# Two-layer trunk with gated recurrence, spatial gating, memory attention and feed-forward

A Trainium2 kernel in Tile, and a series of changes to it. Each change is traced through the code, then its result is given.

The kernel keeps activations as 128-partition tiles for two halves of 512 tokens and streams weight units in the fixed sequence `order`, each split into a high and a low float32r part in five-slot tags `wh` and `wl`. Each product with a weight block takes three matmuls into a PSUM bank; ScalarE and VectorE evacuate, normalize and gate the results, and GpSimd adds squares for the norms. Every RMS norm over the `D` features squares its input tiles in `Sum`, adds them into `self.acc`, and multiplies by `ones_d` on TensorE to get the mean over the features. The normalized tiles `acts[0]` and `acts[1]` are `split` into pairs in `hp`, tag `h`, 32 slots, and stay live while the units of that stage read them. Order comes from the tracked reads and writes of each tile and from slots that are handed out per tag in write order.

## The inputs

The reference program's inputs, by name, type and shape:

~~~text
x: float32 [1, 1024, 1024]
mem: float32 [1, 256, 1024]
mix_norm: float32 [2, 1024]
mem_norm: float32 [2, 1024]
w_mem_kv: float32 [2, 1024, 512]
w_out: float32 [2, 1024, 1024]
hg_w_in: float32 [1, 1024, 3328]
hg_lb: float32 [3, 768]
hg_onorm: float32 [1, 768]
gm_w_in: float32 [1, 1024, 1792]
gm_ln_g: float32 [1, 768]
gm_ln_b: float32 [1, 768]
gm_ws: float32 [1, 6, 128, 128]
gm_bs: float32 [1, 6, 128]
ffn_norm: float32 [2, 1024]
w_ffn_in: float32 [2, 1024, 5632]
w_ffn_out: float32 [2, 2816, 1024]
final_norm: float32 [1024]
~~~

## The kernel

This version passes the check below.

~~~python
from contextlib import ExitStack
import numpy as np
import concourse.bass as bass
import concourse.tile as tile
from concourse import mybir
from concourse._compat import with_exitstack
F32 = mybir.dt.float32
F32R = mybir.dt.float32r
U8 = mybir.dt.uint8
AF = mybir.ActivationFunctionType
ALU = mybir.AluOpType
AX = mybir.AxisListType
P = 128
D = 1024
S = 1024
HALF = 512
KB = D // P
D_TOK = 768
D_MEM = 256
HEADS = 6
M = 256
F_BLOCKS = 22
D_FF = F_BLOCKS * P
EPS = 1e-6
LEVELS = 7
MAIN_AHEAD = 2
LN_EXP_SET = 6
MEM_TAGS = [
    [("f", 4), ("q", 4)] * 4,
    [("k", 2), ("sc", 2), ("g", 2), ("pts", 2)] * 2,
]
C_MIX, C_MEMN, C_FFN, C_FIN, C_ON, C_LNG, C_LNB, C_LB = 0, 16, 32, 48, 56, 62, 68, 74
N_COLS = 92
U_KV = [0, 4]
U_V0 = 8
U_HEAD = 14
U_QM = [32, 40]
U_V1 = 34
U_U = 42
U_WO = [48, 56]
U_FI = [64, 130]
U_FO = [108, 174]
N_UNITS = 196
@with_exitstack
def trunk(ctx: ExitStack, tc: tile.TileContext, xT, memT, wu, cols, wT, bs, ident_in, out):
    nc = tc.nc
    const = ctx.enter_context(tc.tile_pool(name="const", bufs=1))
    xp = ctx.enter_context(tc.tile_pool(name="xp", bufs=16))
    hp = ctx.enter_context(tc.tile_pool(name="hp", bufs=32))
    wp = ctx.enter_context(tc.tile_pool(name="wp", bufs=1))
    nrm = ctx.enter_context(tc.tile_pool(name="nrm", bufs=2))
    ps_mm = ctx.enter_context(tc.tile_pool(name="ps_mm", bufs=4, space=bass.MemoryType.PSUM))
    ps_sm = ctx.enter_context(tc.tile_pool(name="ps_sm", bufs=4, space=bass.MemoryType.PSUM))
    dram = ctx.enter_context(tc.tile_pool(name="dram", bufs=1, space=bass.MemoryType.DRAM))
    def mm_ps():
        return ps_mm.tile([P, HALF], F32, name="mm", tag="mm")
    def sm_ps():
        return ps_sm.tile([P, HALF], F32, name="sm", tag="sm")
    cl = const.tile([P, N_COLS], F32, name="cl")
    nc.sync.dma_start(out=cl, in_=cols)
    mk = const.tile([P, LEVELS - 1, 256], U8, name="mk")
    ones_d = const.tile([P, P], F32, name="ones_d")
    nc.vector.memset(ones_d, 1.0 / D)
    ones_v = const.tile([P, P], F32, name="ones_v")
    nc.vector.memset(ones_v, 1.0 / P)
    gn = const.tile([P, C_LNG], F32, name="gn")
    nc.vector.tensor_scalar(gn, cl[:, :C_LNG], -0.5, None, op0=ALU.mult)
    def gain(c):
        return gn[:, c : c + 1]
    order = []
    order += [U_QM[0], U_QM[0] + 1, U_V0, U_V0 + 1]
    order += [U_KV[0] + i for i in range(4)] + [U_KV[1] + i for i in range(4)]
    for h in range(HEADS):
        if h in (2, 4):
            order += [U_V0 + h, U_V0 + h + 1]
        order += [U_HEAD + 3 * h, U_HEAD + 3 * h + 1]
    order += [U_HEAD + 3 * h + 2 for h in range(HEADS)]
    order += [U_WO[0] + i for i in range(8)]
    def ffn_order(layer):
        r = []
        for g in range(11):
            u = [U_FI[layer] + 2 * f + i for f in (2 * g, 2 * g + 1) for i in range(2)]
            if g == 0:
                r += u
            elif g < 10:
                r += u[:2] + [U_FO[layer] + 2 * g - 2, U_FO[layer] + 2 * g - 1] + u[2:]
            else:
                r += u + [U_FO[layer] + i for i in range(18, 22)]
        return r
    order += ffn_order(0)
    order += [U_V1 + i for i in range(6)] + [U_QM[1], U_QM[1] + 1] + [U_U + i for i in range(6)]
    order += [U_WO[1] + i for i in range(8)]
    order += ffn_order(1)
    ready = {}
    state = {"n": 0, "fetched": 0}
    raws = {}
    def fetch_unit():
        u = order[state["fetched"]]
        state["fetched"] += 1
        raws[u] = wp.tile([P, 1024], F32, name="raw", tag="raw", bufs=2)
        nc.sync.dma_start(out=raws[u], in_=wu[u])
    def load_unit():
        u = order[state["n"]]
        state["n"] += 1
        if u not in raws:
            fetch_unit()
        raw = raws.pop(u)
        wh = wp.tile([P, 1024], F32R, name="wh", tag="wh", bufs=5)
        nc.scalar.copy(wh, raw)
        wl = wp.tile([P, 1024], F32R, name="wl", tag="wl", bufs=5)
        nc.vector.tensor_tensor(wl, raw, wh.bitcast(F32), op=ALU.subtract)
        ready[u] = (wh, wl)
    def unit(u):
        while u not in ready:
            load_unit()
        for _ in range(MAIN_AHEAD):
            at = order.index(u) + MAIN_AHEAD
            if state["n"] <= at and state["n"] < len(order):
                load_unit()
        return ready[u]
    def split(src, name="h"):
        hi = hp.tile([P, HALF], F32R, name=name, tag="h")
        nc.scalar.copy(hi, src)
        lo = hp.tile([P, HALF], F32R, name=name, tag="h")
        nc.vector.tensor_tensor(lo, src, hi.bitcast(F32), op=ALU.subtract)
        return hi, lo
    def mm3(ps, a, b, first, last):
        (ah, al), (bh, bl) = a, b
        nc.tensor.matmul(ps, ah, bh, start=first, stop=False)
        nc.tensor.matmul(ps, ah, bl, start=False, stop=False)
        nc.tensor.matmul(ps, al, bh, start=False, stop=last)
    def cut(pair, sl):
        return pair[0][:, sl], pair[1][:, sl]
    def fm_unit(u, acts, kbs=range(KB), split_kb=None):
        w = unit(u)
        ps = mm_ps()
        kbs = list(kbs)
        for i, kb in enumerate(kbs):
            mm3(ps, cut(w, slice(kb * P, (kb + 1) * P)), acts[kb], i == 0, i == len(kbs) - 1)
        return ps
    def load_log_tables():
        nc.scalar.add_instruction(
            mybir.InstLoadActFuncSet(name=nc.get_next_instruction_name(), act_func_set_id=LN_EXP_SET, ins=[], outs=[])
        )
    class Sum:
        def __init__(self, adder=None, n=HALF, reload=True):
            self.acc, self.tail, self.adder, self.n, self.reload = None, None, adder or nc.gpsimd, n, reload
        def add(self, src, last=False):
            sq = nrm.tile([P, HALF], F32, name="sq", tag="sq" if self.acc is not None else "acc")[:, : self.n]
            square = nc.scalar.activation(sq, src, AF.Square)
            self.square = square if self.reload else None
            if self.acc is None:
                self.acc = sq
            elif last:
                self.tail = sq
            else:
                self.adder.tensor_tensor(self.acc, self.acc, sq, op=ALU.add)
        def rstd(self):
            ps = sm_ps()[:, : self.n]
            nc.tensor.matmul(ps, ones_d, self.acc, start=True, stop=self.tail is None)
            if self.tail is not None:
                nc.tensor.matmul(ps, ones_d, self.tail, start=False, stop=True)
            return rsqrt(ps, self.square, self.n)
    def rsqrt(ps, after, n=HALF):
        r = nrm.tile([P, HALF], F32, name="r", tag="r")[:, :n]
        a = nrm.tile([P, HALF], F32, name="a", tag="a")[:, :n]
        nc.vector.tensor_scalar(a, ps, EPS, None, op0=ALU.add)
        if after is not None:
            with tc.issue_after(after.ins):
                load_log_tables()
        nc.scalar.activation(r, a, AF.Ln)
        nc.scalar.activation(r, r, AF.Exp, scale=-0.5)
        nc.vector.tensor_tensor(a, a, r, op=ALU.mult)
        nc.vector.tensor_tensor(a, a, r, op=ALU.mult)
        nc.vector.scalar_tensor_tensor(r, a, -3.0, r, op0=ALU.add, op1=ALU.mult)
        return r
    def normed(xt, r, col):
        res = []
        for kb in range(KB):
            hf = nrm.tile([P, HALF], F32, name="hf", tag="hf")
            nc.vector.scalar_tensor_tensor(hf, xt[kb], gain(col + kb), r, op0=ALU.mult, op1=ALU.mult)
            res.append(split(hf))
        return res
    load_log_tables()
    xin = [[], []]
    def load_x(half):
        for kb in range(KB):
            t = xp.tile([P, HALF], F32, name="xin", tag="x")
            nc.sync.dma_start(out=t, in_=xT[kb, half])
            xin[half].append(t)
    load_x(0)
    fetch_unit()
    fetch_unit()
    load_x(1)
    ident = const.tile([P, P], F32, name="ident")
    nc.sync.dma_start(out=ident, in_=ident_in)
    acts = [None, None]
    def norm_in(half):
        s = Sum(nc.gpsimd if half else nc.vector, reload=False)
        for kb in range(KB):
            s.add(xin[half][kb])
        acts[half] = normed(xin[half], s.rstd(), C_MIX)
    norm_in(0)
    def together(*chains):
        chains = list(chains)
        while chains:
            chains = [c for c in chains if next(c, chains) is not chains]
    def attention(layer, pool, qm, b, half, into):
        both = [[], []]
        for tp in range(2):
            for j in range(2):
                hd = slice(j * 64, j * 64 + 64)
                ps = sm_ps()
                for i in range(2):
                    t = 2 * tp + i
                    nc.tensor.matmul(
                        ps[:, i * M : (i + 1) * M], qm[hd, t * P : (t + 1) * P], kT[layer][hd, b, :], start=True, stop=True
                    )
                st = pool.tile([P, 8], F32, name="st", tag="st", bufs=4)
                nc.vector.tensor_reduce(st[:, 0:2], ps.rearrange("p (i m) -> p i m", i=2), axis=AX.X, op=ALU.max)
                nc.vector.tensor_scalar(st[:, 2:4], st[:, 0:2], -0.125, None, op0=ALU.mult)
                pr = pool.tile([P, 2, M], F32, name="pr", tag="pr", bufs=4)
                for i in range(2):
                    nc.scalar.activation(
                        pr[:, i, :], ps[:, i * M : (i + 1) * M], AF.Exp, bias=st[:, 2 + i : 3 + i], scale=0.125,
                        accum_out=st[:, 4 + i : 5 + i],
                    )
                nc.vector.reciprocal(st[:, 6:8], st[:, 4:6])
                for i in range(2):
                    nc.vector.tensor_scalar(pr[:, i, :], pr[:, i, :], st[:, 6 + i : 7 + i], None, op0=ALU.mult)
                both[j].append(pr)
                yield
        po = sm_ps()
        for mb in range(2):
            for j in range(2):
                pt = sm_ps()
                for t in range(4):
                    nc.tensor.transpose(
                        pt[:, t * P : (t + 1) * P], both[j][t // 2][:, t % 2, mb * P : (mb + 1) * P], ident
                    )
                pts = pool.tile([P, HALF], F32, name="pts", tag="pts", bufs=2)
                nc.scalar.copy(pts, pt)
                nc.tensor.matmul(
                    po[j * 64 : j * 64 + 64, :], vm[layer][:, mb, b * P + j * 64 : b * P + j * 64 + 64], pts,
                    start=(mb == 0), stop=(mb == 1),
                )
                yield
        o = xp.tile([P, HALF], F32, name="mo", tag="x")
        nc.scalar.copy(o, po)
        into[half][6 + b] = o
    def out_proj(layer, heads, x_old, k_order):
        hs = [[None] * KB, [None] * KB]
        for half in range(2):
            for kb in k_order:
                hs[half][kb] = split(heads[half][kb])
        xn = [[None] * KB, [None] * KB]
        sums = [Sum(), Sum()]
        acts = [None, None]
        LAG = 3
        seq = [(i, 0) for i in range(LAG)]
        for i in range(KB):
            seq.append((i, 1))
            if i + LAG < KB:
                seq.append((i + LAG, 0))
        a_last = seq.index((KB - 1, 0))
        for n, (d, half) in enumerate(seq):
            t = xp.tile([P, HALF], F32, name="xn", tag="x")
            tc.keep_in_program_order(nc.sync.dma_start(out=t, in_=x_old[d, half]))
            ps = fm_unit(U_WO[layer] + d, hs[half], k_order)
            nc.vector.tensor_tensor(t, ps, t, op=ALU.add)
            xn[half][d] = t
            sums[half].add(t)
            if n == a_last or n == len(seq) - 1:
                acts[half] = normed(xn[half], sums[half].rstd(), C_FFN + layer * KB)
        return xn, acts
    def ffn(layer, pool, xn, acts, done):
        hid = {}
        def f_in(f, half):
            pg = fm_unit(U_FI[layer] + 2 * f, acts[half])
            pu = fm_unit(U_FI[layer] + 2 * f + 1, acts[half])
            sg = nrm.tile([P, HALF], F32, name="sq", tag="sq")
            nc.scalar.activation(sg, pg, AF.Silu)
            hf = nrm.tile([P, HALF], F32, name="hf", tag="hf")
            nc.vector.tensor_tensor(hf, pu, sg, op=ALU.mult)
            hi = pool.tile([P, HALF], F32R, name="hh", tag="hid", bufs=16)
            nc.scalar.copy(hi, hf)
            lo = pool.tile([P, HALF], F32R, name="hl", tag="hid", bufs=16)
            nc.vector.tensor_tensor(lo, hf, hi.bitcast(F32), op=ALU.subtract)
            hid[f, half] = (hi, lo)
        def f_out(g, half, last=None):
            ws = [unit(U_FO[layer] + f) for f in (2 * g, 2 * g + 1)]
            for d in range(KB):
                ps = mm_ps()
                for i in range(2):
                    mm3(ps, cut(ws[i], slice(d * P, (d + 1) * P)), hid[2 * g + i, half], i == 0, i == 1)
                nc.vector.tensor_tensor(xn[half][d], ps, xn[half][d], op=ALU.add)
                if last is not None:
                    last.add(xn[half][d])
        for g in range(11):
            if g == 0:
                for half in range(2):
                    for f in range(2):
                        f_in(f, half)
                continue
            for half in range(2):
                f_in(2 * g, half)
            if g < 10:
                for half in range(2):
                    f_out(g - 1, half)
            for half in range(2):
                f_in(2 * g + 1, half)
        for half in range(2):
            s = Sum()
            f_out(9, half)
            f_out(10, half, s)
            done(half, s.rstd())
    lb = const.tile([P, HEADS], F32, name="lb")
    oml = const.tile([P, HEADS], F32, name="oml")
    lt = const.tile([P, 24], F32, name="lt")
    l3 = cl[:, C_LB : C_LB + 18].rearrange("p (r h) -> p r h", r=3)
    nc.vector.tensor_tensor(lt[:, :6], l3[:, 0], l3[:, 1], op=ALU.max)
    nc.vector.tensor_tensor(lt[:, :6], lt[:, :6], l3[:, 2], op=ALU.max)
    le = lt[:, 6:24].rearrange("p (r h) -> p r h", r=3)
    for i in range(3):
        nc.vector.tensor_tensor(le[:, i], l3[:, i], lt[:, :6], op=ALU.subtract)
    nc.scalar.activation(lt[:, 6:24], lt[:, 6:24], AF.Exp)
    nc.vector.tensor_tensor(lt[:, :6], le[:, 0], le[:, 1], op=ALU.add)
    nc.vector.tensor_tensor(lt[:, :6], lt[:, :6], le[:, 2], op=ALU.add)
    nc.vector.reciprocal(lt[:, :6], lt[:, :6])
    nc.vector.tensor_tensor(lb, le[:, 0], lt[:, :6], op=ALU.mult)
    nc.vector.tensor_scalar(oml, lb, -1.0, 1.0, op0=ALU.mult, op1=ALU.add)
    heads = [[None] * KB, [None] * KB]
    with tc.tile_pool(name="m0", bufs=1) as mp:
        vt = {}
        def v_pair(pair, halves=(0, 1)):
            ws = [unit(U_V0 + 2 * pair), unit(U_V0 + 2 * pair + 1)]
            for half in halves:
                tiles = [xp.tile([P, HALF], F32, name="v", tag="x") for _ in range(2)]
                for t in range(4):
                    ps = mm_ps()
                    for kb in range(KB):
                        mm3(
                            ps[:, :256], cut(acts[half][kb], slice(t * P, (t + 1) * P)),
                            cut(ws[kb // 4], slice((kb % 4) * 256, (kb % 4 + 1) * 256)), kb == 0, kb == KB - 1,
                        )
                    for j in range(2):
                        nc.scalar.copy(tiles[j][:, t * P : (t + 1) * P], ps[:, j * P : (j + 1) * P])
                for j in range(2):
                    vt[2 * pair + j, half] = tiles[j]
        qm = {}
        for half in range(2):
            for b in range(2):
                ps = fm_unit(U_QM[0] + b, acts[half])
                t = xp.tile([P, HALF], F32, name="qm", tag="x")
                nc.scalar.copy(t, ps)
                qm[b, half] = t
            if half == 0:
                norm_in(1)
                mt = []
                msum = Sum(reload=False)
                for i in range(4):
                    t = xp.tile([P, HALF], F32, name="memt", tag="x")
                    nc.sync.dma_start(out=t, in_=memT[i])
                    mt.append(t)
                    msum.add(t)
                mps = sm_ps()
                nc.tensor.matmul(mps[:, :M], ones_d, msum.acc[:, :M], start=True, stop=False)
                nc.tensor.matmul(mps[:, :M], ones_d, msum.acc[:, M:], start=False, stop=True)
                mr = rsqrt(mps[:, :M], msum.square, M)
            v_pair(0, [half])
        kT, vm = [], []
        for layer in range(2):
            mh = []
            for i in range(4):
                hf = nrm.tile([P, HALF], F32, name="hf", tag="hf")
                for j in range(2):
                    sl = slice(j * M, (j + 1) * M)
                    nc.vector.scalar_tensor_tensor(
                        hf[:, sl], mt[i][:, sl], gain(C_MEMN + layer * KB + 2 * i + j), mr, op0=ALU.mult, op1=ALU.mult
                    )
                pair = [
                    mp.tile([P, HALF], F32R, name="mh", tag=MEM_TAGS[layer][2 * i + j][0], bufs=MEM_TAGS[layer][2 * i + j][1])
                    for j in range(2)
                ]
                nc.scalar.copy(pair[0], hf)
                nc.vector.tensor_tensor(pair[1], hf, pair[0].bitcast(F32), op=ALU.subtract)
                mh.append(pair)
            def macts(kb, c0, n):
                return cut(mh[kb // 2], slice((kb % 2) * M + c0, (kb % 2) * M + c0 + n))
            kt = const.tile([P, 2, M], F32, name=f"kt{layer}")
            for b in range(2):
                w = unit(U_KV[layer] + b)
                ps = mm_ps()
                for kb in range(KB):
                    mm3(ps[:, :M], cut(w, slice(kb * P, (kb + 1) * P)), macts(kb, 0, M), kb == 0, kb == KB - 1)
                nc.vector.tensor_copy(kt[:, b, :], ps[:, :M])
            v = const.tile([P, 2, M], F32, name=f"vm{layer}")
            ws = [unit(U_KV[layer] + 2), unit(U_KV[layer] + 3)]
            for b in range(2):
                ps = mm_ps()
                for kb in range(KB):
                    mm3(
                        ps[:, :M], macts(kb, b * P, P), cut(ws[kb // 4], slice((kb % 4) * M, (kb % 4 + 1) * M)),
                        kb == 0, kb == KB - 1,
                    )
                nc.vector.tensor_copy(v[:, b, :], ps[:, :M])
            kT.append(kt)
            vm.append(v)
        for l in range(LEVELS - 1):
            n = 1 << l
            t = mp.tile([P, HALF], F32, name="mkf", tag="pr", bufs=4)[:, :256]
            v = t.rearrange("p (c b n) -> p c b n", c=4, n=n)
            tc.keep_in_program_order(nc.gpsimd.memset(t, 1.0))
            for base, step, sgn in ((0, -2 * n, 1), (n - 1, 2 * n, -1)):
                nc.gpsimd.affine_select(
                    out=v, in_=v, pattern=[[0, 4], [step, 64 // n], [0, n]], compare_op=ALU.is_ge, fill=0.0,
                    base=base, channel_multiplier=sgn,
                )
            nc.gpsimd.tensor_copy(mk[:, l, :], t)
        pre = {}
        def head_in(h):
            fs, qs = [], []
            for half in range(2):
                ps = fm_unit(U_HEAD + 3 * h, acts[half])
                f = mp.tile([P, HALF], F32, name="f", tag="f", bufs=4)
                nc.scalar.activation(f, ps, AF.Sigmoid)
                nc.vector.tensor_scalar(f, f, oml[:, h : h + 1], lb[:, h : h + 1], op0=ALU.mult, op1=ALU.add)
                fs.append(f)
            for half in range(2):
                ps = fm_unit(U_HEAD + 3 * h + 1, acts[half])
                q = mp.tile([P, HALF], F32, name="q", tag="q", bufs=4)
                nc.scalar.copy(q, ps)
                qs.append(q)
            pre[h] = (fs, qs)
        def gate(h):
            for half in range(2):
                ps = fm_unit(U_HEAD + 3 * h + 2, acts[half])
                g = mp.tile([P, HALF], F32, name="g", tag="g", bufs=2)
                nc.scalar.activation(g, ps, AF.Sigmoid)
                nc.vector.tensor_tensor(g, ps, g, op=ALU.mult)
                nc.vector.tensor_tensor(heads[half][h], heads[half][h], g, op=ALU.mult)
        st = {}
        def head_mix(h, half):
            f, q = (x[half] for x in pre[h])
            v = vt[h, half]
            k = mp.tile([P, HALF], F32, name="k", tag="k", bufs=2)
            nc.vector.tensor_scalar(k, f, -1.0, 1.0, op0=ALU.mult, op1=ALU.add)
            ps = sm_ps()
            for c in range(4):
                cs = slice(c * P, (c + 1) * P)
                nc.tensor.matmul(ps[:, cs], k[:, cs], q[:, cs], start=True, stop=True)
            sc = mp.tile([P, HALF], F32, name="sc", tag="sc", bufs=2)
            nc.vector.tensor_tensor(
                sc.rearrange("p (c t) -> p c t", c=4), ps.rearrange("p (c t) -> p c t", c=4),
                ident.unsqueeze(1).broadcast_to([P, 4, P]), op=ALU.mult,
            )
            qd = q
            nc.vector.tensor_tensor(qd, q, f, op=ALU.mult)
            yield
            tot = f
            for l in range(LEVELS):
                n = 1 << l
                ps = sm_ps()
                top = l == LEVELS - 1
                for c in range(4):
                    cs = slice(c * P, c * P + (64 if top else P))
                    nc.tensor.matmul(
                        ps[: 64 if top else P, c * 64 : (c + 1) * 64], k[:, cs],
                        qd[:, c * P : (c + 1) * P].rearrange("p (b u n) -> p b u n", u=2, n=n)[:, :, 1, :],
                        start=True, stop=True,
                    )
                to = sc.rearrange("p (b u n) -> p b u n", u=2, n=n)[:, :, 1, :]
                found = ps[:, :256].rearrange("p (b n) -> p b n", n=n)
                if top:
                    nc.scalar.copy(to[:64], found[:64])
                else:
                    nc.vector.copy_predicated(to, mk[:, l, :].rearrange("p (b n) -> p b n", n=n), found)
                nb = HALF // (2 * n)
                pair = tot[:, : 2 * nb].rearrange("p (b u) -> p b u", u=2)
                for dst, u in ((qd, 1), (k, 0)):
                    view = dst.rearrange("p (b u n) -> p b u n", u=2, n=n)[:, :, u, :]
                    nc.vector.tensor_tensor(
                        view, view, pair[:, :, 1 - u : 2 - u].broadcast_to([P, nb, n]), op=ALU.mult
                    )
                new = mp.tile([P, nb], F32, name=f"tot{l}", tag=f"tot{l}", bufs=2)
                nc.vector.tensor_tensor(new, pair[:, :, 0], pair[:, :, 1], op=ALU.mult)
                tot = new
                yield
            ps = sm_ps()
            for c in range(4):
                cs = slice(c * P, (c + 1) * P)
                nc.tensor.transpose(ps[:, cs], k[:, cs], ident)
            kt = f
            nc.scalar.copy(kt, ps)
            yield
            pu = sm_ps()
            yield
            for c in range(4):
                cs = slice(c * P, (c + 1) * P)
                nc.tensor.matmul(pu[:, cs], kt[:, cs], v[:, cs], start=True, stop=True)
            po = sm_ps()
            s = st.get(h)
            for c in range(4):
                cs = slice(c * P, (c + 1) * P)
                if s is not None:
                    nc.tensor.matmul(po[:, cs], s, qd[:, cs], start=True, stop=False)
                nc.tensor.matmul(po[:, cs], v[:, cs], sc[:, cs], start=s is None, stop=True)
                new = mp.tile([P, P], F32, name="s", tag="s", bufs=4)
                if s is None:
                    nc.vector.tensor_copy(new, pu[:, cs])
                else:
                    nc.vector.scalar_tensor_tensor(
                        new, s, tot[:, c : c + 1], pu[:, cs], op0=ALU.mult, op1=ALU.add
                    )
                s = new
            st[h] = s
            yield
            sq = nrm.tile([P, HALF], F32, name="sq", tag="sq")
            square = nc.scalar.activation(sq, po, AF.Square)
            pm = sm_ps()
            nc.tensor.matmul(pm, ones_v, sq, start=True, stop=True)
            r = rsqrt(pm, square)
            o = v
            nc.vector.scalar_tensor_tensor(o, po, gain(C_ON + h), r, op0=ALU.mult, op1=ALU.mult)
            heads[half][h] = o
        for h in range(HEADS):
            if h in (2, 4):
                v_pair(h // 2)
            head_in(h)
            chains = [head_mix(h, 0), head_mix(h, 1)]
            if h < 4:
                chains.append(attention(0, mp, qm[h // 2, h % 2], h // 2, h % 2, heads))
            together(*chains)
        for h in range(HEADS):
            gate(h)
    xs = dram.tile([KB, 2, P, HALF], F32, name="xs")
    xn, acts = out_proj(0, heads, xT, [6, 7, 0, 1, 2, 3, 4, 5])
    nxt = [None, None]
    def to_layer1(half, r):
        for d in range(KB):
            nc.sync.dma_start(out=xs[d, half], in_=xn[half][d])
        nxt[half] = normed(xn[half], r, C_MIX + KB)
    with tc.tile_pool(name="f0", bufs=1) as fp:
        ffn(0, fp, xn, acts, to_layer1)
    acts = nxt
    heads = [[None] * KB, [None] * KB]
    with tc.tile_pool(name="m1", bufs=1) as mp:
        wt = mp.tile([P, HEADS, P], F32, name="wt")
        nc.sync.dma_start(out=wt, in_=wT)
        tri = nrm.tile([P, HALF], F32, name="tri", tag="acc")[:, :P]
        nc.gpsimd.memset(tri, 1.0)
        nc.gpsimd.affine_select(
            out=tri, in_=tri, pattern=[[1, P]], compare_op=ALU.is_ge, fill=0.0, base=0, channel_multiplier=-1
        )
        nc.vector.tensor_tensor(wt, wt, tri.unsqueeze(1).broadcast_to([P, HEADS, P]), op=ALU.mult)
        bg = mp.tile([P, HEADS, P], F32, name="bg")
        nc.sync.dma_start(out=bg.rearrange("p g t -> p (g t)"), in_=bs.partition_broadcast(P))
        lb128 = mp.tile([P, HEADS], F32, name="lb128")
        nc.vector.tensor_scalar(lb128, cl[:, C_LNB : C_LNB + 6], float(P), None, op0=ALU.mult)
        for i in range(2):
            ps = sm_ps()
            nc.tensor.matmul(ps[:, :384], ones_v, wt[:, 3 * i : 3 * i + 3, :], start=True, stop=True)
            for j in range(3):
                g = 3 * i + j
                nc.vector.scalar_tensor_tensor(
                    bg[:, g, :], ps[:, j * P : (j + 1) * P], lb128[:, g : g + 1], bg[:, g, :], op0=ALU.mult, op1=ALU.add
                )
        vz = [[mp.tile([P, D_TOK], F32, name="vz", tag="vz", bufs=8) for _ in range(4)] for _ in range(2)]
        bn = nrm.tile([P, HALF], F32, name="bn", tag="acc")[:, :144].rearrange("p (t c s) -> p t c s", c=3, s=6)
        for c, half in ((0, 0), (1, 0), (0, 1), (1, 1), (2, 0), (2, 1)):
            ws = [unit(U_V1 + 2 * c), unit(U_V1 + 2 * c + 1)]
            for t in range(4):
                ps = mm_ps()
                for kb in range(KB):
                    mm3(
                        ps[:, :256], cut(acts[half][kb], slice(t * P, (t + 1) * P)),
                        cut(ws[kb // 4], slice((kb % 4) * 256, (kb % 4 + 1) * 256)), kb == 0, kb == KB - 1,
                    )
                dst = vz[half][t][:, c * 256 : (c + 1) * 256]
                nc.scalar.activation(dst, ps[:, :256], AF.Gelu)
                nc.vector.bn_stats(bn[:, half * 4 + t, c, :], dst)
        qm = {}
        for b in range(2):
            for half in range(2):
                ps = fm_unit(U_QM[1] + b, acts[half])
                t = xp.tile([P, HALF], F32, name="qm", tag="x")
                nc.scalar.copy(t, ps)
                qm[b, half] = t
        mv = mp.tile([P, 8, 2], F32, name="mv")
        for t in range(8):
            nc.vector.bn_aggr(mv[:, t, :], bn[:, t].rearrange("p c s -> p (c s)"))
        va = mp.tile([P, 8], F32, name="va")
        vr = mp.tile([P, 8], F32, name="vr")
        nc.vector.tensor_scalar(va, mv[:, :, 1], EPS, None, op0=ALU.add)
        nc.scalar.activation(vr, va, AF.Ln)
        nc.scalar.activation(vr, vr, AF.Exp, scale=-0.5)
        nc.vector.tensor_tensor(va, va, vr, op=ALU.mult)
        nc.vector.tensor_tensor(va, va, vr, op=ALU.mult)
        nc.vector.tensor_scalar(va, va, -0.5, 1.5, op0=ALU.mult, op1=ALU.add)
        nc.vector.tensor_tensor(vr, vr, va, op=ALU.mult)
        sv = [[None] * HEADS, [None] * HEADS]
        for half in range(2):
            for t in range(4):
                n = half * 4 + t
                nc.vector.tensor_scalar(
                    vz[half][t], vz[half][t], mv[:, n, 0:1], vr[:, n : n + 1], op0=ALU.subtract, op1=ALU.mult
                )
            for g in range(HEADS):
                ps = sm_ps()
                for t in range(4):
                    nc.tensor.matmul(
                        ps[:, t * P : (t + 1) * P], vz[half][t][:, g * P : (g + 1) * P], wt[:, g, :],
                        start=True, stop=True,
                    )
                o = xp.tile([P, HALF], F32, name="sv", tag="x")
                nc.vector.scalar_tensor_tensor(
                    o.rearrange("p (n t) -> p n t", n=4), ps.rearrange("p (n t) -> p n t", n=4),
                    cl[:, C_LNG + g : C_LNG + g + 1], bg[:, g, :].unsqueeze(1).broadcast_to([P, 4, P]),
                    op0=ALU.mult, op1=ALU.add,
                )
                sv[half][g] = o
        for g in range(HEADS):
            for half in range(2):
                ps = fm_unit(U_U + g, acts[half])
                u = nrm.tile([P, HALF], F32, name="sq", tag="sq")
                nc.scalar.activation(u, ps, AF.Gelu)
                nc.vector.tensor_tensor(sv[half][g], sv[half][g], u, op=ALU.mult)
                heads[half][g] = sv[half][g]
            if g < 4:
                together(attention(1, mp, qm[g // 2, g % 2], g // 2, g % 2, heads))
    xn, acts = out_proj(1, heads, xs, [6, 7, 0, 1, 2, 3, 4, 5])
    def final(half, r):
        for d in range(KB):
            o = nrm.tile([P, HALF], F32, name="hf", tag="hf")
            nc.vector.scalar_tensor_tensor(o, xn[half][d], gain(C_FIN + d), r, op0=ALU.mult, op1=ALU.mult)
            nc.sync.dma_start(out=out[d, half], in_=o)
    with tc.tile_pool(name="f1", bufs=1) as fp:
        ffn(1, fp, xn, acts, final)
def _cols_unit(w, c0):
    return w[:, c0 : c0 + P].reshape(KB, P, P).transpose(1, 0, 2).reshape(P, 1024)
def _moving_units(w, c0):
    a = w[:, c0 : c0 + 256].reshape(2, 4, P, 256).transpose(0, 2, 1, 3)
    return [a[0].reshape(P, 1024), a[1].reshape(P, 1024)]
def _pack(v):
    f = {k: np.asarray(a) for k, a in v.items()}
    units = []
    for i in range(2):
        w = f["w_mem_kv"][i]
        units += [_cols_unit(w, 0), _cols_unit(w, P)] + _moving_units(w, D_MEM)
    w = f["hg_w_in"][0]
    for p in range(3):
        units += _moving_units(w, 2 * D_TOK + 256 * p)
    for h in range(HEADS):
        for part in (1, 0, 3):
            units.append(_cols_unit(w, part * D_TOK + h * P))
    units += [_cols_unit(w, 4 * D_TOK), _cols_unit(w, 4 * D_TOK + P)]
    w = f["gm_w_in"][0]
    for p in range(3):
        units += _moving_units(w, D_TOK + 256 * p)
    units += [_cols_unit(w, 2 * D_TOK), _cols_unit(w, 2 * D_TOK + P)]
    units += [_cols_unit(w, g * P) for g in range(HEADS)]
    for i in range(2):
        units += [_cols_unit(f["w_out"][i], d * P) for d in range(KB)]
    for i in range(2):
        w = f["w_ffn_in"][i]
        for j in range(F_BLOCKS):
            units += [_cols_unit(w, j * P), _cols_unit(w, D_FF + j * P)]
        units += [f["w_ffn_out"][i][j * P : (j + 1) * P] for j in range(F_BLOCKS)]
    assert len(units) == N_UNITS
    def col(a):
        return a.reshape(-1, P).T
    cols = np.concatenate(
        [col(f[n]) for n in ("mix_norm", "mem_norm", "ffn_norm", "final_norm", "hg_onorm", "gm_ln_g", "gm_ln_b", "hg_lb")],
        axis=1,
    )
    return {
        "xT": f["x"][0].T.reshape(KB, P, 2, HALF).transpose(0, 2, 1, 3),
        "memT": f["mem"][0].T.reshape(4, 2, P, M).transpose(0, 2, 1, 3).reshape(4, P, HALF),
        "wu": np.stack(units),
        "cols": cols,
        "wT": f["gm_ws"][0].transpose(2, 0, 1),
        "bs": f["gm_bs"].reshape(-1),
        "ident": np.eye(P, dtype=np.float32),
    }
def kernel(**inputs):
    import concourse.bacc as _bacc
    from concourse.bass_utils import run_bass_kernel_spmd as _run
    nc = _bacc.Bacc("TRN2", target_bir_lowering=False, num_devices=1, dynamic_dma_scratch_size=1024)
    arrays, args = {}, []
    for name, a in _pack(inputs).items():
        a = np.ascontiguousarray(a)
        arrays[f"in_{name}_dram"] = a
        args.append(nc.dram_tensor(f"in_{name}_dram", a.shape, mybir.dt.from_np(a.dtype), kind="ExternalInput").ap())
    args.append(nc.dram_tensor("out_0_dram", (KB, 2, P, HALF), F32, kind="ExternalOutput").ap())
    with tile.TileContext(nc) as tc:
        trunk(tc, *args)
    r = _run(nc, [arrays], core_ids=[0])
    got = r.results[0]["out_0_dram"]
    return got.transpose(1, 3, 0, 2).reshape(1, S, D)
~~~

## The check

Each version is built for the chip and then run in the instruction-level simulator with its race detector on. The run must end, and the outputs must be finite and agree with the reference within bounds. A version can fail by a data race (a PSUM bank conflict among them), a semaphore race, a deadlock, NaN or inf, wrong values, a read of memory that it has not written, or a refusal by the build. The simulator fills memory that was never written with NaN and refuses most reads of bytes that still belong to an earlier tile. Tile gives a tile its slot at its first write; tiles of one tag take their slots in the order in which the code first writes them, while other ready work may be reordered; a deadlock over slots is found when the kernel is built.

## Change 1, to the kernel above

This one passes the check and is taken as given; a later change starts from it.

~~~diff
--- before.py
+++ after.py
@@ -143,10 +143,15 @@
             mybir.InstLoadActFuncSet(name=nc.get_next_instruction_name(), act_func_set_id=LN_EXP_SET, ins=[], outs=[])
         )
     class Sum:
-        def __init__(self, adder=None, n=HALF, reload=True):
+        def __init__(self, adder=None, n=HALF, reload=True, pool=nrm, tag="sq", bufs=None):
             self.acc, self.tail, self.adder, self.n, self.reload = None, None, adder or nc.gpsimd, n, reload
+            self.count = 0
+            self.at = (pool, {"tag": tag} if bufs is None else {"tag": tag, "bufs": bufs})
         def add(self, src, last=False):
-            sq = nrm.tile([P, HALF], F32, name="sq", tag="sq" if self.acc is not None else "acc")[:, : self.n]
+            if self.acc is None:
+                sq = nrm.tile([P, HALF], F32, name="acc", tag="acc")[:, : self.n]
+            else:
+                sq = self.at[0].tile([P, HALF], F32, name="sq", **self.at[1])[:, : self.n]
             square = nc.scalar.activation(sq, src, AF.Square)
             self.square = square if self.reload else None
             if self.acc is None:
~~~

## Change 2, on top of change 1

~~~diff
--- before.py
+++ after.py
@@ -145,7 +145,6 @@
     class Sum:
         def __init__(self, adder=None, n=HALF, reload=True, pool=nrm, tag="sq", bufs=None):
             self.acc, self.tail, self.adder, self.n, self.reload = None, None, adder or nc.gpsimd, n, reload
-            self.count = 0
             self.at = (pool, {"tag": tag} if bufs is None else {"tag": tag, "bufs": bufs})
         def add(self, src, last=False):
             if self.acc is None:
@@ -201,7 +200,7 @@
     nc.sync.dma_start(out=ident, in_=ident_in)
     acts = [None, None]
     def norm_in(half):
-        s = Sum(nc.gpsimd if half else nc.vector, reload=False)
+        s = Sum(nc.gpsimd, reload=False, pool=hp, tag="h") if half else Sum(nc.vector, reload=False)
         for kb in range(KB):
             s.add(xin[half][kb])
         acts[half] = normed(xin[half], s.rstd(), C_MIX)
@@ -362,7 +361,7 @@
             if half == 0:
                 norm_in(1)
                 mt = []
-                msum = Sum(reload=False)
+                msum = Sum(reload=False, pool=mp, tag="f", bufs=4)
                 for i in range(4):
                     t = xp.tile([P, HALF], F32, name="memt", tag="x")
                     nc.sync.dma_start(out=t, in_=memT[i])
~~~

The change drops `count`, places the later squares of `norm_in(1)` in `hp` under tag `h`, and places those of `msum` in `mp` under tag `f`. Two things are to be checked: whether the `h` slots suffice for those squares beside the tiles of `acts[0]` and `acts[1]`, and whether the `f` slots taken by `msum` are released before the `mh` tiles need them.

`split` writes two `h` tiles for each of eight `kb`, so `acts[0]` holds 16 of the 32 slots of `hp`. `norm_in(1)` then writes seven later squares, `kb` 1 to 7, because the first goes to `nrm` as `acc`. That makes 23. Each square has one reader, the `nc.gpsimd` add into `self.acc`, and that add waits for no `h` slot. The 16 tiles of `acts[1]` follow in tag order. They are made from `hf`, which reads `r`, and `r` comes from the `ones_d` matmul on `acc` after all seven adds. The squares are therefore released by then, and 16 plus 16 fill the 32 slots exactly.

`msum` writes three later squares, the first tiles of tag `f` in `mp`, into four slots. `MEM_TAGS[0]` gives `f` to four `mh` tiles, each copied from an `hf` that reads `mr`. `mr` needs both matmuls on `msum.acc`, hence all three adds. The squares are read and released before the first `mh` tile can be written, and four tiles fit four slots. `count` was read by no line.

Verdict: it passes the check.

Result: the version passed the check.

## Change 3, on top of change 2

~~~diff
--- before.py
+++ after.py
@@ -361,7 +361,7 @@
             if half == 0:
                 norm_in(1)
                 mt = []
-                msum = Sum(reload=False, pool=mp, tag="f", bufs=4)
+                msum = Sum(nc.vector, reload=False, pool=mp, tag="f", bufs=4)
                 for i in range(4):
                     t = xp.tile([P, HALF], F32, name="memt", tag="x")
                     nc.sync.dma_start(out=t, in_=memT[i])
~~~

The change passes `nc.vector` as the adder of `msum`, so its squares are summed on that engine in place of the default `nc.gpsimd`. Two things are to be checked: whether the adds into `msum.acc` finish before the two `ones_d` matmuls read its halves, and whether the in-order vector queue can reach those adds without waiting on work that needs their `f` slots.

`msum.add` writes the first square as `msum.acc`; the squares for `i` 1 to 3 are then added by three `tensor_tensor` calls, each reading and rewriting `acc`. The two `ones_d` matmuls read `msum.acc[:, :M]` and `msum.acc[:, M:]`, which those adds write. The Trainium skill's VectorE page says that the drain after an op does not protect a same-engine read-after-write. Here the tracked accesses of `acc` put a wait between successive adds and before the matmuls. All four squares are in both halves when they are read.

Ahead of the adds in code order on VectorE stand `rsqrt`, `normed` and the `lo` subtractions of `norm_in(1)`. They need the seven `nc.gpsimd` adds, a matmul and `h` slots, and none uses tag `f`. The three `msum` squares are the first tiles of `f`, so ScalarE finds a free slot for each among the four without any release. Later `f` tiles, `mh` and then the heads' `f`, come behind them in tag order, and `mh` depends on `mr`, hence on the adds. No VectorE work waiting for those slots can stand in front of them.

Verdict: it passes the check.

Result: the version passed the check.

## Change 4, on top of change 2

~~~diff
--- before.py
+++ after.py
@@ -361,7 +361,7 @@
             if half == 0:
                 norm_in(1)
                 mt = []
-                msum = Sum(reload=False, pool=mp, tag="f", bufs=4)
+                msum = Sum(reload=False, pool=hp, tag="h")
                 for i in range(4):
                     t = xp.tile([P, HALF], F32, name="memt", tag="x")
                     nc.sync.dma_start(out=t, in_=memT[i])
~~~

The change moves the later squares of `msum` from `mp` under tag `f` with four buffers to `hp` under tag `h`. Two things are to be checked: whether `hp` has `h` slots for these squares at their place in the write order, given the lifetimes of `acts[0]` and `acts[1]`, and whether `msum.acc` holds all four squares before the `ones_d` matmuls read it.

`acts[0]` is 16 `h` tiles and `acts[1]` is another 16. `norm_in(1)` writes the second group before `msum` starts, so all 32 slots of `hp` are taken when the first later `msum` square, `i` equal to 1, asks for one. Every one of those tiles is read by `head_in` and `gate` for all six heads, so none is released before the `U_HEAD` units have been used.

Those units start at index 12 of `order`. Tag `wh` has five slots, filled in order. After the `U_QM[0]` and `U_V0` units are done, the slots hold the four `U_KV[0]` units and the first `U_KV[1]` unit. Their matmuls read `macts`, hence `mh`, hence `mr`, hence `msum.acc` with its adds, hence the square that has no slot. The second `U_KV[1]` unit cannot get a `wh` slot, no `U_HEAD` unit follows, and no `h` slot is freed: the circle closes.

As for `msum.acc`, three adds stand before the `ones_d` matmuls and order them rightly, but the first add never receives its input. The schedule cannot be completed at build time.

Verdict: it deadlocks.

Result: the version deadlocked.

~~~text
DeadlockException: Deadlock detected!
Tile sq_385 (needed by I-386, InstActivation from kernel.py::154) is waiting for a slot of tag 'h' of pool 'hp' (bufs=32); all of that tag's slots are held by h_161, h_163, h_167, h_169, h_173, h_175, h_179, h_181, h_185, h_187, h_191, h_193, h_197, h_199, h_203, h_205, h_333, h_335, h_339, h_341, h_345, h_347, h_351, h_353, h_357, h_359, h_363, h_365, h_369, h_371, h_375, h_377.
Tile wh_797 (needed by I-798, InstTensorCopy from kernel.py::109) is waiting for a slot of tag 'wh' (without tag= or offset=, a tile's tag is its name) of pool 'wp' (bufs=5); all of that tag's slots are held by wh_411, wh_417, wh_726, wh_758, wh_791.
[cut]
~~~
